# A change to a kernel

A Trainium2 kernel in raw Bass. Each change is traced through the code before it is run; then its result is given, and at the end why.

## The inputs

From the reference program:

~~~python
D_MODEL = 1024
BATCH = 1
SEQ = 256
DEPTH = 2
DEC_BATCH = 8
DEC_SEQ = 8
PAST_LEN = 1024
PAGE_SIZE = 128
N_A = DEPTH // 2
N_B = DEPTH - N_A
HEAD_DIM = 64
H_A = D_MODEL // HEAD_DIM
H_B = D_MODEL // HEAD_DIM
D_FF = ((8 * D_MODEL // 3 + 255) // 256) * 256
LORA_W = 64
LORA_A = 64
LORA_V = 32
LORA_G = 128
ATTN_BLOCK = 128
RMS_EPS = 1e-6
LNX_EPS = 64e-5
kernel_name = 'rwkv7_fox_yoco_macaron_step'
~~~

The reference program's inputs, by name, type and shape:

~~~text
x_prompt: float32 [1, 256, 1024]
x_sample: float32 [8, 8, 1024]
cache_k: float32 [80, 128, 16, 64]
cache_v: float32 [80, 128, 16, 64]
cache_logf: float32 [80, 128, 16]
state_wkv: float32 [1, 8, 16, 64, 64]
state_shift: float32 [1, 8, 1024]
page_table: int32 [8, 8]
ffn_norm: float32 [2, 2, 1024]
ffn_w_in: float32 [2, 2, 1024, 5632]
ffn_w_out: float32 [2, 2, 2816, 1024]
mix_norm: float32 [2, 1024]
rw_mu: float32 [1, 6, 1024]
rw_w_rkv: float32 [1, 3, 1024, 1024]
rw_w0: float32 [1, 1024]
rw_w1: float32 [1, 1024, 64]
rw_w2: float32 [1, 64, 1024]
rw_a0: float32 [1, 1024]
rw_a1: float32 [1, 1024, 64]
rw_a2: float32 [1, 64, 1024]
rw_v0: float32 [0, 1024]
rw_v1: float32 [0, 1024, 32]
rw_v2: float32 [0, 32, 1024]
rw_g1: float32 [1, 1024, 128]
rw_g2: float32 [1, 128, 1024]
rw_k_k: float32 [1, 1024]
rw_k_a: float32 [1, 1024]
rw_r_k: float32 [1, 16, 64]
rw_lnx_w: float32 [1, 1024]
rw_lnx_b: float32 [1, 1024]
rw_w_o: float32 [1, 1024, 1024]
kv_norm: float32 [1024]
w_kv: float32 [1024, 2048]
k_norm: float32 [64]
w_f: float32 [1024, 16]
b_f: float32 [16]
fox_w_q: float32 [1, 1024, 1024]
fox_q_norm: float32 [1, 64]
fox_w_o: float32 [1, 1024, 1024]
~~~

## The kernel

This version passes the check below. Parts that the changes do not touch are left out, as marked.

~~~python
from contextlib import ExitStack
import numpy as np
import concourse.bass as bass
from concourse import mybir
P = 128
D = 1024
DT = D // P
TP, BS, TS = 256, 8, 64
T = TP + TS
QS = TS // BS
H, HD = 16, 64
HP = H // 2
FF = 2816
# ... lines 14 to 16 left out
C = 64
# ... lines 18 to 20 left out
SLOTS = 4
# ... lines 22 to 33 left out
    first, owner = {}, []
    def add(name, n, who="d"):
        first[name] = len(owner)
# ... lines 37 to 137 left out
def plan_slabs():
    slabs, first_slab, low_rank, count = [], {}, {}, [0] * SLOTS
# ... lines 140 to 169 left out
def const_arrays():
# ... lines 171 to 202 left out
    part, hd = i % C // H, i % H
# ... lines 204 to 219 left out
def build(nc, A, O):
    first, owner = plan_tiles()
# ... lines 222 to 225 left out
    freed = {"d": [0], "a": [0]}
# ... lines 227 to 235 left out
    slabs, first_slab, low_rank = plan_slabs()
    norms = ["ffn0", "mix0", "ffn1", "kv", "mix1", "ffn3"]
    split_norms = ["ffn0", "ffn1", "kv", "ffn2", "mix1", "ffn3"]
    with ExitStack() as ctx:
# ... lines 240 to 242 left out
        def S(name):
            if name not in sems:
                sems[name] = ctx.enter_context(nc.semaphore(name))
            return sems[name]
        TW = DT * T
# ... lines 248 to 259 left out
        root, rs = (x[:, 0:T] for x in s_pr)
        pt_sb = sb("pt_sb", [1, BS * PAGES], I32)
        ps = ctx.enter_context(nc.psum_tensor("ps", [P, 8, 512], F32))
# ... lines 263 to 273 left out
        def prm(name, m, row=0):
            r = row_of[name] + row * DT + m
            return par[:, r // P, r % P:r % P + 1]
# ... lines 277 to 302 left out
        xn_hi, xn_lo = feat(arena_r[:, o_xh:o_xh + TW]), feat(xn_r[:, :])
# ... lines 304 to 309 left out
        tile_done = S("tile_done")
        dve_freed = S("dve_freed_bank")
        act_freed = S("act_freed_bank")
        def bank(t, n=512, rows_=P):
            return ps[0:rows_, t % 8, 0:n]
        w_in = A["ffn_w_in"].rearrange("l s k m -> (l s) k m")
        w_out = A["ffn_w_out"].rearrange("l s k m -> (l s) k m")
        def cols(w, k0, k1, c0, n):
            return w[k0 * P:k1 * P, c0:c0 + n].rearrange("(k p) m -> p k m", p=P)
# ... lines 319 to 322 left out
        def slab(slot, k, n=256):
            return slot_(slot)[:, 0:k * n].rearrange("p (k m) -> p k m", k=k)
        def part(s, hi):
            slot, k, _ = slabs[s]
            return slot_(slot, True)[:, hi * SLAB:hi * SLAB + k * 256].rearrange("p (k m) -> p k m", k=k)
        def raw(s):
            return slab(slabs[s][0], slabs[s][1])
# ... lines 330 to 430 left out
        TURNED, OWN = slice(256, 384), slice(384, 384 + TS)
# ... lines 432 to 435 left out
        turn_at = {turned: n for n, turned in enumerate(turn_list)}
        def turn_bank(b, j, half):
            return PAGE_BANKS[(2 * turn_at[b, j] + half) % 4]
# ... lines 439 to 445 left out
        def _(sp):
            free_at = [None] * SLOTS
            def load(slot, pieces, frees):
                if free_at[slot]:
                    sp.wait_ge(*free_at[slot])
                for dst, src in pieces:
                    sp.dma_start(dst, src).then_inc(S(f"slab{slot}"), 16)
                free_at[slot] = frees
            def free_after(s, sem, value):
                free_at[slabs[s][0]] = (sem, value)
            def load_slab(s, src):
                load(slabs[s][0], [(raw(s), src)], None)
            def load_dense(name):
                for q in range(4):
                    s = first_slab[name] + q
                    load_slab(s, cols(dense[name], 0, DT, 256 * q, 256))
                    free_after(s, tile_done, tl(name, 2 * q + 1) + 1)
            def load_ffn(n, between=None):
# ... lines 464 to 472 stand in the diff
                        src = w[:, bass.ds(i * 512 + (j // 2 * 256 + j % 2 * FF), 256)]
                        slot = slabs[s0 + j][0]
                        sp.dma_start(slab(slot, DT), src.rearrange("(k p) m -> p k m", p=P)
                                     ).then_inc(S(f"slab{slot}"), 16)
                for j in range(4):
                    free_after(s0 + j, tile_done, base + 32 + 2 * j + 2)
                for j in range(2):
                    load_slab(s0 + 20 + j, cols(w, 0, DT, 2560 + j * FF, 256))
                    free_after(s0 + 20 + j, tile_done, base + 40 + 2 * j + 2)
                for mp in range(4):
                    for s3 in range(3):
                        s = first_slab[f"down{n}"] + 3 * mp + s3
                        k0, k1 = 8 * s3, min(8 * s3 + 8, FT)
                        load_slab(s, cols(w_out[n], k0, k1, 256 * mp, 256))
                        if s3 < 2:
                            free_after(s, S("down_slab_used"), 8 * n + 2 * mp + s3 + 1)
                        else:
                            free_after(s, tile_done, first[f"down{n}"] + 2 * mp + 2)
# ... lines 491 to 497 stand in the diff
                sp.dma_start(const[:, FIRST_CONST:], A["const"][:, FIRST_CONST:]).then_inc(S("consts_in"), 16)
                sp.dma_start(arena[0:BS, 6 * TW:6 * TW + D], A["state_shift"][0]).then_inc(S("shift_in"), 16)
                sp.dma_start(w_f, A["w_f"].rearrange("(k p) n -> p k n", p=P)).then_inc(S("wf_in"), 16)
                sp.dma_start(b_f[0:H, :], A["b_f"].rearrange("(h a) -> h a", a=1)).then_inc(S("wf_in"), 16)
                sp.dma_start(pt_sb[:, :], A["page_table"].rearrange("(a b) n -> a (b n)", a=1)).then_inc(S("pt_in"), 16)
            load_ffn(0, other_consts)
            load(LORA, [(wa1[:, :, 0:64], A["rw_w1"][0].rearrange("(k p) m -> p k m", p=P)),
                        (wa1[:, :, 64:128], A["rw_a1"][0].rearrange("(k p) m -> p k m", p=P)),
                        (wa2[0:HD, :], A["rw_w2"][0]), (wa2[HD:P, :], A["rw_a2"][0])],
                 (tile_done, first["wa2"] + 2 * DT))
            sp.dma_start(g1, A["rw_g1"][0].rearrange("(k p) m -> p k m", p=P)).then_inc(S("gate_in"), 16)
            sp.dma_start(g2, A["rw_g2"][0]).then_inc(S("gate_in"), 16)
            for name in "krv":
                load_dense(name)
            load_slab(first_slab["wo"], cols(dense["wo"], 0, DT, 0, 256))
            def store_states(p):
                sp.wait_ge(act_freed, freed["a"][first[f"SS{p}"] + 2])
                sp.dma_start(O["wkv_sample"][0, :, 2 * p:2 * p + 2, :, :].rearrange("b e i j -> (e i) b j"),
                             state_out[p % 3].rearrange("p (b j) -> p b j", b=BS)).then_inc(S(f"state_out{p % 3}"), 16)
            free_at[0] = (dve_freed, freed["d"][first[f"Y{CHUNKS - 1}"] + 2])
# ... lines 518 to 520 left out
            for q in range(1, 3):
                s = first_slab["wo"] + q
                load_slab(s, cols(dense["wo"], 0, DT, 256 * q, 256))
# ... lines 524 to 530 left out
            load_slab(s, cols(dense["wo"], 0, DT, 768, 256))
# ... lines 532 to 537 left out
            sp.wait_ge(S("pt_in"), 16)
            def page_of(b, j):
                G = b * PAGES + j
                return sp.value_load(pt_sb[0:1, G:G + 1], min_val=0, max_val=A["cache_k"].shape[0] - 1)
            def load_k(b, j):
                G = b * PAGES + j
                if G >= K_BUFFERS:
                    sp.wait_ge(S("page_turned"), G - K_BUFFERS + 1)
                sp.dma_start(k_page(b, j), A["cache_k"][bass.ds(page_of(b, j), 1)].rearrange("a t h d -> (a t) (h d)")
                             ).then_inc(k_page_in(b, j)[0], 16)
            def load_v(b, j):
                if b:
                    sp.wait_ge(S("v_page_free"), (b - 1) * PAGES + j + 1)
                sp.dma_start(v_page(j), A["cache_v"][bass.ds(page_of(b, j), 1)].rearrange("a t h d -> (a t) (h d)")
                             ).then_inc(S(f"v_page{j}"), 16)
            sp.wait_ge(tile_done, first["down2"] + DT)
            for j in range(PAGES - 1):
                load_v(0, j)
            for q in range(3):
                sp.wait_ge(tile_done, first["q"] + 2 * q + 2)
                for j in range(4 * q, 4 * q + 4):
                    load_k(j // PAGES, j % PAGES)
            sp.wait_ge(S("page_space"), 1)
# ... lines 561 to 583 left out
            for i in range(6):
                t, g, j = first["y"] + i, i % 3, i // 3
                sp.wait_ge(*((act_freed, freed["a"][t + 1]) if i % 2 else (dve_freed, freed["d"][t + 1])))
                dst = O["y_prompt"][0, g * P:(g + 1) * P] if g < 2 else O["y_sample"].rearrange("b t d -> (b t) d")
                sp.dma_start(dst[:, j * 512:(j + 1) * 512], y_tok[0:P if g < 2 else TS, g, j * 512:(j + 1) * 512]
                             ).then_inc(S("y_stored"), 16)
            sp.wait_ge(S("y_stored"), 96)
        @block.tensor
        def _(pe):
            def begin(t):
                if t >= 8:
                    who = owner[t - 8]
                    pe.wait_ge({"d": dve_freed, "a": act_freed}[who], freed[who][t - 7])
            def end(mm):
                mm.then_inc(tile_done, 1)
            def split(s):
                pe.wait_ge(S("w_lo"), s + 1)
            def mm3(out, s, k, mt, x_hi, x_lo, first_, last):
                cs = slice(mt * P, (mt + 1) * P)
                pe.matmul(out, part(s, 1)[:, k, cs], x_hi, start=first_, stop=False)
                pe.matmul(out, part(s, 1)[:, k, cs], x_lo, start=False, stop=False)
                return pe.matmul(out, part(s, 0)[:, k, cs], x_hi, start=False, stop=last)
            def dve_done(t):
                pe.wait_ge(dve_freed, freed["d"][t + 1])
            def act_done(t):
                pe.wait_ge(act_freed, freed["a"][t + 1])
            def norm(name):
                t = first["norm_" + name]
                begin(t)
                pe.wait_ge(S("squares"), norms.index(name) + 1)
                end(pe.matmul(bank(t, T), ones, root[:, :], start=True, stop=True))
            def gemm(name, x_hi, x_lo, ready=None, norm_name=None, parts=range(4)):
                for q in parts:
# ... lines 617 to 620 left out
                        (k, mt) for mt in range(2) for k in range(DT)]
                    for k, mt in order:
                        if k == 0:
                            begin(t + mt)
                        if ready and q == mt == 0:
                            if norm_name and k == DT - 1:
                                norm(norm_name)
                            pe.wait_ge(ready[0], ready[1] + k + 1)
                        mm = mm3(bank(t + mt, T), s, k, mt, x_hi[:, k, :], x_lo[:, k, :], k == 0, k == DT - 1)
                        if k == DT - 1:
# ... lines 631 to 641 stand in the diff
                        if stop and k == DT - 1 and j == mt == 0:
                            norm("ffn0")
                        mm = pe.matmul(ps[:, (base + mt) % 8, 0:T], part(j, s_hi)[:, k, mt * P:(mt + 1) * P], x[:, k, :],
                                       start=start and k == 0, stop=stop and k == DT - 1)
                        if stop and k == DT - 1:
# ... lines 647 to 656 stand in the diff
                one_pass(1, 1, low)
                pe.wait_ge(S("w_lo"), 2)
                one_pass(1, 0, high, stop=True)
            def ffn(n):
                name = f"ffn{n}"
                base, s0 = first[f"up{n}"], first_slab[f"up{n}"]
                d0 = freed["d"][base]
                xr = xn_ready(name)
                def up(j, k, mt):
                    mm = mm3(ps[:, (base + 2 * j + mt) % 8, 0:T], s0 + j % 4, k, mt, x_hi[name][:, k, :],
# ... lines 667 to 669 left out
                for j in range(4):
# ... lines 671 to 674 left out
                    split(s0 + j)
                    order = [(k, mt) for k in range(DT) for mt in range(2)] if j == 0 else [
                        (k, mt) for mt in range(2) for k in range(DT)]
                    for k, mt in order:
                        if k == 0:
                            begin(base + 2 * j + mt)
# ... lines 681 to 685 left out
                with pe.Fori(1, 5) as i:
                    for j in range(4):
                        pe.wait_ge(S("w_lo"), i * 4 + (s0 + j + 1))
                        order = [(k, mt) for k in range(DT) for mt in range(2)] if j == 0 else [
                            (k, mt) for mt in range(2) for k in range(DT)]
                        for k, mt in order:
                            if k == 0:
                                pe.wait_ge(dve_freed, i * 8 + (d0 + 2 * j + mt - 7))
                            up(j, k, mt)
                for j in (20, 21):
                    split(s0 + j)
                    for mt in range(2):
                        begin(base + 2 * j + mt)
# ... lines 699 to 701 left out
                for mp in range(4):
                    for s3 in range(3):
# ... lines 704 to 706 left out
                        for mt in range(2):
                            t = down + 2 * mp + mt
                            if s3 == 0:
                                begin(t)
                            for k in range(k0, k1):
                                if mp == mt == 0:
                                    pe.wait_ge(S("hid_split"), FT * n + k + 1)
                                mm = mm3(bank(t, T), s, k - k0, mt, hid_hi[:, k, :], hid_lo[:, k, :],
                                         k == 0, k == FT - 1)
                            if s3 == 2:
                                end(mm)
# ... lines 718 to 729 stand in the diff
                t = first["x"] + m
                end(pe.transpose(ps[:, t % 8, TP:T], xt[0:TS, 2, m * P:(m + 1) * P], ident[0:TS, 0:TS]))
            ffn(0)
            t = first["norm_mix0"]
            begin(t)
            pe.wait_ge(S("squares"), norms.index("mix0") + 1)
            for g, c0 in enumerate((0, P, T - P)):
                mm = pe.matmul(ps[:, t % 8, g:g + 1], root[:, c0:c0 + P], ones[:, 0:1], start=True, stop=True)
            end(mm)
# ... lines 739 to 741 left out
            begin(t)
# ... lines 743 to 747 left out
            begin(t)
# ... lines 749 to 755 left out
            begin(t)
            pe.wait_ge(S(f"slab{LORA}"), low_rank[1])
# ... lines 758 to 770 left out
            for m in range(DT):
                for e, pr in enumerate((slice(0, HD), slice(HD, P))):
                    t = first["wa2"] + 2 * m + e
                    begin(t)
# ... lines 775 to 777 left out
            for j in range(2):
                t = first["shift_out"] + j
                begin(t)
# ... lines 781 to 784 left out
            def head_sums(name, src, ready):
                for m in range(DT):
                    t = first[name] + m
                    begin(t)
                    pe.wait_ge(ready, m + 1)
                    end(pe.matmul(bank(t, T), pair, src[:, m, :], start=True, stop=True))
            def head_totals(name, src, ready, parts=1, ms=range(DT)):
# ... lines 792 to 794 left out
                for m in ms:
                    pe.wait_ge(ready, m + 1)
# ... lines 797 to 1145 left out
            def turn_space(b, j, half):
                n = turn_at[b, j]
                if n >= 2:
                    pe.wait_ge(S("turned_dve" if half else "turned_act"), n - 1)
# ... lines 1150 to 1161 left out
            def turn_probabilities(b):
                for half in range(2):
                    pe.wait_ge(S("p_row"), b * 3 + 2 * half + 1)
# ... lines 1165 to 1329 left out
        def _(act):
            def filled(t):
                act.wait_ge(tile_done, t + 1)
            def hi(s):
                slot, k, value = slabs[s]
                act.wait_ge(S(f"slab{slot}"), value)
                act.activation(part(s, 1), raw(s), ACT.Copy).then_inc(S("w_hi"), 1)
# ... lines 1337 to 1343 left out
            def high(name, m):
                act.activation(x_hi[name][:, m, :], h[:, m, :], ACT.Copy, scale=prm(*gain[name][:1], m, gain[name][1])
                               ).then_inc(S("xn_hi"), 1)
            def next_input(name, src, m):
                act.wait_ge(dve_freed, freed["d"][first[src] + m + 1])
# ... lines 1349 to 1351 left out
            def root_mean(name):
                t = first["norm_" + name]
                filled(t)
                act.activation(root[:, :], bank(t, T), ACT.Sqrt, bias=eps, scale=1.0 / D).then_inc(act_freed, 1)
            def gemm(name, norm_next=None):
                for q in range(4):
                    hi(first_slab[name] + q + 2)
# ... lines 1359 to 1361 left out
            def ffn(n):
                base, s0 = first[f"up{n}"], first_slab[f"up{n}"]
                d0 = freed["d"][base]
                def ups(i):
                    for j in range(4):
                        slot, _, value = slabs[s0 + j + 2]
                        act.wait_ge(S(f"slab{slot}"), i * 16 + value)
                        act.activation(part(s0 + j + 2, 1), raw(s0 + j + 2), ACT.Copy).then_inc(S("w_hi"), 1)
                        if i is peeled and j == 0 and n != 2:
                            root_mean(f"ffn{n}")
                        for mt in range(2):
                            if j % 2 == 0:
                                act.wait_ge(dve_freed, i * 8 + (d0 + 2 * j + mt + 1))
                                act.activation(sg[:, j + mt, :], sg[:, j + mt, :], ACT.Silu
                                               ).then_inc(S("silu_ready"), 1)
                            else:
                                act.wait_ge(dve_freed, i * 8 + (d0 + 2 * j + mt + 1))
                                f = 2 * (j // 2) + mt
                                act.activation(hid_hi[:, bass.ds(i * 4 + f, 1), :], hid[:, bass.ds(i * 4 + f, 1), :],
                                               ACT.Copy).then_inc(S("hid_hi"), 1)
# ... lines 1382 to 1385 left out
                for j in range(2):
                    hi(s0 + 22 + j)
                    for mt in range(2):
                        if j == 0:
                            act.wait_ge(dve_freed, d0 + 40 + mt + 1)
                            act.activation(sg[:, mt, :], sg[:, mt, :], ACT.Silu).then_inc(S("silu_ready"), 1)
                        else:
                            act.wait_ge(dve_freed, d0 + 42 + mt + 1)
                            act.activation(hid_hi[:, 20 + mt, :], hid[:, 20 + mt, :], ACT.Copy
                                           ).then_inc(S("hid_hi"), 1)
                for mp in range(4):
                    for s3 in range(3):
                        s = first_slab[f"down{n}"] + 3 * mp + s3 + 2
                        if s < len(slabs) and (n, mp, s3) != (0, 3, 2):
                            hi(s)
                    if n < 3:
                        for m in (2 * mp, 2 * mp + 1):
                            next_input(("mix0", "kv", "mix1")[n], f"down{n}", m)
                        if n == 0 and mp == 2:
# ... lines 1405 to 1415 stand in the diff
            ffn(0)
            t = first["norm_mix0"]
            filled(t)
            act.activation(rms_col, bank(t, 3), ACT.Sqrt, bias=eps, scale=1.0 / D).then_inc(act_freed, 1)
            hi(first_slab["k"] + 1)
            def high_inputs(name):
                for m in range(DT):
                    act.wait_ge(S("xs_raw"), mixes.index(name) * DT + m + 1)
                    act.activation(xs_hi[name][:, m, :], A_(mix_buf[name])[:, m, :], ACT.Copy).then_inc(S("xs_hi"), 1)
            high_inputs("k")
            filled(first["wa1"])
            act.activation(root[0:HD, :], bank(first["wa1"], T, HD), ACT.Tanh)
            act.activation(root[HD:P, :], ps[HD:P, first["wa1"] % 8, 0:T], ACT.Copy).then_inc(act_freed, 1)
            hi(first_slab["k"] + 2)
            for m in range(DT):
                for e, (out, bias) in enumerate(((A_(6), "rw_w0"), (A_(7), "rw_a0"))):
                    t = first["wa2"] + 2 * m + e
                    filled(t)
                    act.activation(out[:, m, :], bank(t, T), ACT.Sigmoid, bias=prm(bias, m)).then_inc(act_freed, 1)
            high_inputs("r")
            for q in range(3, 6):
                hi(first_slab["k"] + q)
            for m in range(DT):
                act.wait_ge(dve_freed, freed["d"][tl("k", m) + 1])
                act.activation(chunks(A_(10)[:, m, :]), Km[m], ACT.Square, scale=prm("rw_k_k", m)
                               ).then_inc(S("kk_sq"), 1)
            high_inputs("v")
            def r_out(q):
                for m in (2 * q, 2 * q + 1):
                    filled(tl("r", m))
                    act.activation(Rf[:, m, :], bank(tl("r", m), T), ACT.Copy).then_inc(act_freed, 1)
            hi(first_slab["r"] + 2)
            act.wait_ge(dve_freed, freed["d"][first["kk_norm"] + 1])
            act.activation(root[:, :], rs[:, :], ACT.Sqrt).then_inc(S("kk_root"), 1)
            act.wait_ge(S("shift_stored"), 32)
            r_out(0)
            hi(first_slab["r"] + 3)
            r_out(1)
            hi(first_slab["r"] + 4)
            r_out(2)
            r_out(3)
            hi(first_slab["r"] + 5)
            for m in range(DT):
                act.activation(Bm[m], chunks(A_(7)[:, m, :]), ACT.Identity, scale=prm("rw_k_a", m),
                               bias=omka[:, m:m + 1]).then_inc(S("k_scale"), 1)
            act.wait_ge(S("decay_sums"), 1)
            act.activation(A_(10), A_(9), ACT.Exp, scale=-DECAY).then_inc(S("decays"), 1)
            act.activation(A_(6), A_(6), ACT.Exp, scale=-DECAY).then_inc(S("decays"), 1)
            act.wait_ge(S("decays"), 2)
            act.activation(A_(9), A_(9), ACT.Exp, scale=DECAY).then_inc(S("decays"), 1)
            hi(first_slab["v"] + 2)
            hi(first_slab["v"] + 3)
# ... lines 1468 to 1504 left out
            def copy_removal_products(c):
# ... lines 1506 to 1510 left out
                for hf in range(2):
                    for e in range(2):
                        act.wait_ge(dve_freed, freed["d"][first[f"G{'ab'[hf]}{c}"] + e + 1])
# ... lines 1514 to 1517 left out
            def centred(c):
# ... lines 1519 to 1522 left out
                act.activation(chunk(Yf, c), yc, ACT.Copy).then_inc(act_freed, 1)
# ... lines 1524 to 1527 left out
            def affine(c, m0=0, m1=DT):
                act.wait_ge(S("y_scaled"), 4 * c + 4)
                for m in range(m0, m1):
                    act.activation(chunk(Yf, c)[:, m, :], chunk(Yf, c)[:, m, :], ACT.Identity,
                                   scale=prm("rw_lnx_w", m), bias=prm("rw_lnx_b", m)).then_inc(S("y_affine"), 1)
            def wo_high(c):
                act.wait_ge(S("wo_raw"), c + 1)
                act.activation(chunk(AR_(3), c), chunk(Yf, c), ACT.Copy).then_inc(S("wo_hi"), 1)
# ... lines 1536 to 1562 left out
            for m in range(DT):
                filled(first["g2"] + m)
                act.activation(gf[:, m, :], bank(first["g2"] + m, T), ACT.Copy).then_inc(act_freed, 1)
# ... lines 1566 to 1592 left out
            for p in range(HP):
                if p >= 3:
                    act.wait_ge(S(f"state_out{p % 3}"), 16 * (p // 3))
                for g in range(2):
                    t = first[f"SS{p}"] + g
                    filled(t)
                    act.activation(state_out[p % 3][:, g * 256:(g + 1) * 256], bank(t, 256), ACT.Copy).then_inc(act_freed, 1)
# ... lines 1600 to 1611 left out
            act.wait_ge(dve_freed, freed["d"][first["wo"] + DT])
            act.activation(wf_hi, w_f, ACT.Copy).then_inc(S("wf_hi"), 1)
            ffn(1)
            def head_roots(name, src_name, src, dst, sq_sem, norm_name, ahead=4, out=None):
                for q in range(4):
# ... lines 1617 to 1620 left out
                    for m in (2 * q, 2 * q + 1):
                        act.wait_ge(dve_freed, freed["d"][first[src_name] + m + 1])
# ... lines 1623 to 1625 left out
                act.activation(to, bank(first[name], to.shape[1]), ACT.Sqrt, bias=eps,
                               scale=1.0 / HD).then_inc(act_freed, 1)
# ... lines 1628 to 1634 left out
            for g, n in ((0, P), (1, P), (2, TS)):
                for j in range(2):
                    t = first["v_tok"] + 2 * g + j
                    filled(t)
                    act.activation(v_tok[0:n, g, j * 512:(j + 1) * 512], bank(t, 512, n), ACT.Copy).then_inc(act_freed, 1)
# ... lines 1640 to 1654 left out
            def probability_copy(b):
                act.wait_ge(S("p_turned"), b + 1)
                act.activation(p_T[:, 0:4, :], ps[:, turn_bank(b, PAGES, 0), :].rearrange("p (g c) -> p g c", g=4),
                               ACT.Copy).then_inc(S("turned_act"), 1)
            def fox_columns(hd):
                act.wait_ge(S("fox_turned"), hd + 1)
                act.activation(pT[:, hd % 2, :], ps[:, FOX, 0:3 * P], ACT.Copy).then_inc(S("fox_pT"), 1)
# ... lines 1662 to 1668 left out
            def out_high(m):
                act.wait_ge(S("fox_out"), m + 1)
                act.activation(oT_hi[:, m, 0:TP], oT[:, m, 0:TP], ACT.Copy).then_inc(S("o_hi"), 1)
            def past_forget(b, half):
# ... lines 1673 to 1676 left out
                elif not half:
                    act.wait_ge(dve_freed, freed["d"][first["q"] + DT])
# ... lines 1679 to 1724 left out
            act.activation(oT_hi[:, :, TP:T], oT[:, :, TP:T], ACT.Copy).then_inc(S("o_hi"), 1)
            gemm("fo", "ffn3")
            ffn(3)
            for i in (1, 3, 5):
# ... lines 1729 to 1731 left out
                act.activation(y_tok[0:n, g, j * 512:(j + 1) * 512], bank(t, 512, n), ACT.Copy).then_inc(act_freed, 1)
        @block.vector
        def _(dve):
# ... lines 1735 to 1739 left out
            def filled(t):
                dve.wait_ge(tile_done, t + 1)
            def free(ins, n=1):
                ins.then_inc(dve_freed, n)
            TT, TS_, STT, CP = dve.tensor_tensor, dve.tensor_scalar, dve.scalar_tensor_tensor, dve.tensor_copy
            def low(out, x, high):
                return TT(out, x, high.bitcast(F32), ALU.subtract)
            def lo(s):
                dve.wait_ge(S("w_hi"), s + 1)
                low(part(s, 0), raw(s), part(s, 1)).then_inc(S("w_lo"), 1)
            def inverse_root(name):
                t = first["norm_" + name]
                dve.wait_ge(act_freed, freed["a"][t + 1])
                link(dve.reciprocal(rs[:, :], root[:, :]))
            def low_input(name, m):
                dve.wait_ge(S("xn_hi"), split_norms.index(name) * DT + m + 1)
                STT(x_lo[name][:, m, :], h[:, m, :], prm(gain[name][0], m, gain[name][1]),
                    x_hi[name][:, m, :].bitcast(F32), ALU.mult, ALU.subtract).then_inc(S("xn_split"), 1)
# ... lines 1758 to 1773 left out
            def mixer_norm(param):
                dve.wait_ge(act_freed, freed["a"][first["norm_mix0"] + 1])
# ... lines 1776 to 1784 left out
                dve.sem_inc(dve_freed, 1)
            def ffn(n):
                base, s0 = first[f"up{n}"], first_slab[f"up{n}"]
                def ups(i):
                    for j in range(4):
                        dve.wait_ge(S("w_hi"), i * 4 + (s0 + j + 3))
                        low(part(s0 + j + 2, 0), raw(s0 + j + 2), part(s0 + j + 2, 1)).then_inc(S("w_lo"), 1)
                        if i is peeled and j == 0 and n != 2:
                            inverse_root(f"ffn{n}")
                        if j % 2 == 0:
                            for mt in range(2):
                                dve.wait_ge(tile_done, i * 8 + (base + 2 * j + mt + 1))
                                b_ = (base + 2 * j + mt) % 8
                                free(TT(sg[:, j + mt, :], ps[:, b_, 0:T], rs[:, :], ALU.mult))
                            continue
                        dve.wait_ge(S("silu_ready"), i * 4 + (n * FT + j + 1))
                        for mt in range(2):
                            f = 2 * (j // 2) + mt
                            TT(sg[:, f, :], sg[:, f, :], rs[:, :], ALU.mult).then_inc(S("gate_scaled"), 1)
# ... lines 1804 to 1810 left out
                        for mt in range(2):
                            f = 2 * (j // 2) + mt
                            dve.wait_ge(S("hid_hi"), i * 4 + (n * FT + f + 1))
                            low(hid_lo[:, bass.ds(i * 4 + f, 1), :], hid[:, bass.ds(i * 4 + f, 1), :],
# ... lines 1815 to 1819 left out
                lo(s0 + 22)
                for mt in range(2):
                    filled(base + 40 + mt)
                    free(TT(sg[:, mt, :], bank(base + 40 + mt, T), rs[:, :], ALU.mult))
                lo(s0 + 23)
                dve.wait_ge(S("silu_ready"), n * FT + FT)
                for mt in range(2):
                    TT(sg[:, mt, :], sg[:, mt, :], rs[:, :], ALU.mult).then_inc(S("gate_scaled"), 1)
# ... lines 1828 to 1831 left out
                for mt in range(2):
                    dve.wait_ge(S("hid_hi"), n * FT + 20 + mt + 1)
                    low(hid_lo[:, 20 + mt, :], hid[:, 20 + mt, :], hid_hi[:, 20 + mt, :]).then_inc(S("hid_split"), 1)
                following = ("mix0", "kv", "mix1", None)[n]
                for mp in range(4):
                    for s3 in range(3):
                        s = first_slab[f"down{n}"] + 3 * mp + s3 + 2
                        if s < len(slabs) and (mp, s3) != (3, 2):
                            lo(s)
                    for m in (2 * mp, 2 * mp + 1):
                        if m == DT - 2 and following in gain:
                            lo(first_slab[f"down{n}"] + 13)
                        filled(first[f"down{n}"] + m)
                        free(STT(h[:, m, :], bank(first[f"down{n}"] + m, T), 0.5, h[:, m, :], ALU.mult, ALU.add))
                        if following and 0 < m < DT - 1:
                            next_input(following, m - 1)
                if following in gain:
                    low_input(following, DT - 2)
                    low_input(following, DT - 1)
# ... lines 1851 to 1868 stand in the diff
            ffn(0)
            mixer_norm("mix_norm")
            xs_sample = xn[:, :, TP:T].rearrange("p m (b t) -> p m b t", b=BS)
            df = A_(0)
            df_s = df[:, :, TP:T].rearrange("p m (b t) -> p m b t", b=BS)
            for ms in (slice(0, 4), slice(4, DT)):
                TT(df[:, ms, 1:TP], xn[:, ms, 0:TP - 1], xn[:, ms, 1:TP], ALU.subtract)
                TS_(df[:, ms, 0:1], xn[:, ms, 0:1], -1.0, None, ALU.mult)
                TT(df_s[:, ms, :, 1:QS], xs_sample[:, ms, :, 0:QS - 1], xs_sample[:, ms, :, 1:QS], ALU.subtract)
                TT(df_s[:, ms, :, 0], shT[:, ms, :], xs_sample[:, ms, :, 0], ALU.subtract).then_inc(S("df_ready"), 1)
            def mixed(name, row, m, dst):
                return STT(dst[:, m, :], df[:, m, :], prm("rw_mu", m, mix_row[row]), xn[:, m, :], ALU.mult, ALU.add)
            def mixed_low(name, m):
                dve.wait_ge(S("xs_hi"), mixes.index(name) * DT + m + 1)
                x = mix_buf[name]
                low(AR_(x)[:, m, :], A_(x)[:, m, :], xs_hi[name][:, m, :]).then_inc(S("xs_split"), 1)
# ... lines 1885 to 1897 left out
            def head_rn(name, root_, rn):
                dve.wait_ge(act_freed, freed["a"][first[name] + 1])
                dve.reciprocal(rn, root_).then_inc(S("rn_ready"), 1)
            def copy_out(name, dst, ahead=4, between=(), norm_name=None):
                def banks(q):
                    for m in (2 * q, 2 * q + 1):
                        t = tl(name, m)
                        filled(t)
                        if norm_name:
                            free(TT(dst[:, m, :], bank(t, T), rs[:, :], ALU.mult))
                        else:
                            free(CP(dst[:, m, :], bank(t, T)))
                for q in range(4):
                    if name in first_slab and q < ahead:
                        lo(first_slab[name] + q + 2)
                    if norm_name and q == 0 and name != "vv":
                        inverse_root(norm_name)
                    if q < len(between):
                        between[q]()
# ... lines 1917 to 1957 left out
            dve.reciprocal(rs[:, :], root[:, :]).then_inc(S("rn_ready"), 1)
# ... lines 1959 to 1974 left out
            dve.wait_ge(dve_freed, freed["d"][first["kk_rep"] + DT])
# ... lines 1976 to 2000 left out
            dve.wait_ge(act_freed, freed["a"][tl("r", DT - 1) + 1])
# ... lines 2002 to 2041 left out
            def inverse_deviation(c):
                dve.wait_ge(act_freed, freed["a"][first[f"var{c}"] + 1])
                dve.reciprocal(rn_, rn_).then_inc(S("y_rn"), 1)
            def scaled(c):
# ... lines 2046 to 2050 left out
                dve.wait_ge(dve_freed, freed["d"][first[f"rep{c}"] + 4])
# ... lines 2052 to 2057 left out
            def wo_low(c):
                dve.wait_ge(S("wo_hi"), c + 1)
                low(chunk(AR_(9), c), chunk(Yf, c), chunk(AR_(3), c)).then_inc(S("wo_split"), 1)
# ... lines 2061 to 2066 left out
            def inverse(c):
# ... lines 2068 to 2070 left out
                for lv in lvs:
# ... lines 2072 to 2079 left out
                    dve.wait_ge(dve_freed, freed["d"][first[f"DDT{c}_{lv}"] + 2])
# ... lines 2081 to 2090 left out
                if c == 1:
                    dve.wait_ge(act_freed, freed["a"][first["g2"] + DT])
# ... lines 2093 to 2101 left out
            for c in range(CHUNKS):
# ... lines 2103 to 2118 left out
                if sample:
                    for hf in range(2):
# ... lines 2121 to 2123 left out
                        dve.wait_ge(act_freed, freed["a"][first[f"own_state{hf}"] + 2])
# ... lines 2125 to 2169 left out
            low(wf_lo, w_f, wf_hi).then_inc(S("wf_split"), 1)
# ... lines 2171 to 2176 left out
            def logf_start():
# ... lines 2178 to 2180 left out
                dve.wait_ge(dve_freed, freed["d"][t + 1])
# ... lines 2182 to 2225 left out
            dve.wait_ge(dve_freed, freed["d"][t + 1])
            dve.sem_inc(S("logf_tok_ready"), 1)
            ffn(2)
            def past_copies():
# ... lines 2230 to 2244 left out
                dve.wait_ge(dve_freed, freed["d"][t + 1])
# ... lines 2246 to 2282 left out
            dve.wait_ge(dve_freed, freed["d"][first["q_rep"] + DT])
# ... lines 2284 to 2301 left out
            def out_low(m):
                dve.wait_ge(S("o_hi"), m + 1)
                low(oT_lo[:, m, 0:TP], oT[:, m, 0:TP], oT_hi[:, m, 0:TP]).then_inc(S("o_split"), 1)
# ... lines 2305 to 2347 left out
            dve.wait_ge(dve_freed, freed["d"][first["q_rep"] + DT])
# ... lines 2349 to 2398 left out
            low(oT_lo[:, :, TP:T], oT[:, :, TP:T], oT_hi[:, :, TP:T]).then_inc(S("o_split"), 1)
# ... lines 2400 to 2402 left out
            dve.wait_ge(dve_freed, freed["d"][first["down3"] + DT])
# ... lines 2404 to 2409 left out
        def _(pool):
            pool.wait_ge(S("param_in"), 16)
            pool.wait_ge(S(f"slab{LORA}"), low_rank[1])
# ... lines 2413 to 2417 left out
            pool.wait_ge(dve_freed, freed["d"][first["shift_out"] + 2])
# ... lines 2419 to 2421 left out
            def state_in_(b):
                if b >= 2:
                    pool.wait_ge(tile_done, first[f"state_in{b // 2 - 1}"] + b % 2 + 1)
                pool.dma_start(state_in[b % 2][0:HD, :].rearrange("p (g j) -> p g j", g=H),
                               A["state_wkv"][0, b].rearrange("g i j -> i g j")).then_inc(S(f"state_in{b % 2}"), 16)
# ... lines 2427 to 2429 left out
            def joins(c, lvs):
                pool.wait_ge(S("LR1_ready"), c + 1)
                for lv in lvs:
                    k = join_count[c, lv]
                    if k >= 2:
                        before = next(x for x in join_count if join_count[x] == k - 2)
                        pool.wait_ge(tile_done, first[f"Z{before[0]}_{before[1]}"] + 2)
# ... lines 2437 to 2445 left out
            pool.wait_ge(dve_freed, freed["d"][first["wkv_prompt"] + 2])
# ... lines 2447 to 2453 left out
            pool.wait_ge(act_freed, freed["a"][first[f"tokK{CHUNKS - 1}"] + 1])
# ... lines 2455 to 2459 left out
            for name, src in (("v", v_tok), ("k", k_tok)):
                for g in range(3):
                    t = first[name + "_tok"] + 2 * g + 2
                    pool.wait_ge(*((dve_freed, freed["d"][t]) if name == "k" else (act_freed, freed["a"][t])))
# ... lines 2464 to 2498 left out
def kernel(**inputs):
# ... lines 2500 to 2502 left out
    arrays, A, O = {}, {}, {}
# ... lines 2504 to 2507 left out
    for name, a in given.items():
        arrays["in_" + name] = a
        A[name] = nc.dram_tensor("in_" + name, a.shape, mybir.dt.from_np(a.dtype), kind="ExternalInput").ap()
    for name, shape in _OUTS:
        O[name] = nc.dram_tensor("out_" + name, shape, F32, kind="ExternalOutput").ap()
# ... lines 2513 to 2515 left out
~~~

## The check

Each version is built for the chip and then run in the instruction-level simulator with its race detector on. The run must end, and the outputs must be finite and agree with the reference within bounds. A version can fail by a data race, a semaphore race, a deadlock, NaN or inf, wrong values, a read of memory that it has not written, or a refusal by the build. The simulator fills memory that was never written with NaN and refuses most reads of bytes that still belong to an earlier tile.

## Change 1, to the kernel above

~~~diff
--- before.py
+++ after.py
@@ -464,9 +464,13 @@
                 base, s0 = first[f"up{n}"], first_slab[f"up{n}"]
                 w = w_in[n]
                 for j in range(4):
-                    if j == 2 and between:
-                        between()
-                    load_slab(s0 + j, cols(w, 0, DT, j // 2 * 256 + j % 2 * FF, 256))
+                    if n == j == 0:
+                        sp.dma_start(raw(0)[:, 0:4], cols(w, 0, 4, 0, 256)).then_inc(S("first_half"), 16)
+                        load(slabs[0][0], [(raw(0)[:, 4:8], cols(w, 4, 8, 0, 256))], None)
+                    else:
+                        load_slab(s0 + j, cols(w, 0, DT, j // 2 * 256 + j % 2 * FF, 256))
+                if between:
+                    between()
                 with sp.Fori(1, 5) as i:
                     for j in range(4):
                         sp.wait_ge(tile_done, i * 8 + (base - 8 + 2 * j + 2))
@@ -491,7 +495,7 @@
             xt = arena[:, 3 * TW:3 * TW + 3 * D].rearrange("p (g d) -> p g d", g=3)
             sp.dma_start(const[:, 0:FIRST_CONST], A["const"][:, 0:FIRST_CONST]).then_inc(S("const_in"), 16)
             for g in range(2):
-                sp.dma_start(xt[:, g, :], A["x_prompt"][0, g * P:(g + 1) * P, :]).then_inc(S("x_in"), 16)
+                sp.dma_start(xt[:, g, :], A["x_prompt"][0, g * P:(g + 1) * P, :]).then_inc(S(f"x_in{g}"), 16)
             sp.dma_start(xt[0:TS, 2, :], A["x_sample"].rearrange("b t d -> (b t) d")).then_inc(S("xs_in"), 16)
             sp.dma_start(par_f[:, 0:rows], A["params"]).then_inc(S("param_in"), 16)
             def other_consts():
@@ -631,11 +635,13 @@
                             end(mm)
             def xn_ready(name):
                 return S("xn_split"), split_norms.index(name) * DT
-            def one_pass(j, s_hi, x, ready=None, start=False, stop=False):
+            def one_pass(j, s_hi, x, ready=None, start=False, stop=False, second=None):
                 base = first["up0"] + 2 * j
                 for k in range(DT):
                     if ready:
                         pe.wait_ge(S(ready), k + 1)
+                    if k == 4 and second:
+                        pe.wait_ge(S(second), 1)
                     for mt in range(2):
                         if start and k == 0:
                             begin(base + mt)
@@ -647,10 +653,10 @@
                             end(mm)
             def first_slabs():
                 high, low = x_hi["ffn0"], x_lo["ffn0"]
-                pe.wait_ge(S("w_hi"), 1)
-                one_pass(0, 1, high, "xn_hi", start=True)
-                pe.wait_ge(S("w_lo"), 1)
-                one_pass(0, 0, high)
+                pe.wait_ge(S("first_hi"), 1)
+                one_pass(0, 1, high, "xn_hi", start=True, second="w_hi")
+                pe.wait_ge(S("first_lo"), 1)
+                one_pass(0, 0, high, second="w_lo")
                 pe.wait_ge(S("w_hi"), 2)
                 one_pass(1, 1, high, start=True)
                 one_pass(0, 1, low, "xn_split", stop=True)
@@ -718,12 +724,16 @@
                         if s3 < 2:
                             mm.then_inc(S("down_slab_used"), 1)
             xt = arena[:, 3 * TW:3 * TW + 3 * D].rearrange("p (g d) -> p g d", g=3)
+            pe.wait_ge(S("warm_ready"), 1)
+            for _ in range(10):
+                pe.matmul(ps[:, 0, 0:P], rs[:, 0:P], rs[:, 0:P], start=True, stop=True)
             pe.wait_ge(S("const_in"), 16)
-            pe.wait_ge(S("x_in"), 32)
-            for m in range(DT):
-                t = first["x"] + m
-                begin(t)
-                for g in range(2):
+            for g in range(2):
+                pe.wait_ge(S(f"x_in{g}"), 16)
+                for m in range(DT):
+                    t = first["x"] + m
+                    if g == 0:
+                        begin(t)
                     pe.transpose(ps[:, t % 8, g * P:(g + 1) * P], xt[:, g, m * P:(m + 1) * P], ident)
             pe.wait_ge(S("xs_in"), 16)
             for m in range(DT):
@@ -1405,11 +1415,19 @@
                             act.activation(fstat[:, 0, 0:1], eps, ACT.Sqrt)
             act.wait_ge(S("eps_ready"), 2)
             act.activation(fstat[:, 0, 0:1], eps, ACT.Sqrt)
-            hi(0)
-            act.wait_ge(S("param_in"), 16)
-            for m in range(DT):
+            def first_high(m):
                 act.wait_ge(dve_freed, freed["d"][first["x"] + m + 1])
                 high("ffn0", m)
+            act.wait_ge(S("param_in"), 16)
+            first_high(0)
+            first_high(1)
+            act.wait_ge(S("first_half"), 16)
+            act.activation(part(0, 1)[:, 0:4], raw(0)[:, 0:4], ACT.Copy).then_inc(S("first_hi"), 1)
+            first_high(2)
+            act.wait_ge(S(f"slab{slabs[0][0]}"), 16)
+            act.activation(part(0, 1)[:, 4:8], raw(0)[:, 4:8], ACT.Copy).then_inc(S("w_hi"), 1)
+            for m in range(3, DT):
+                first_high(m)
             hi(1)
             for m in range(DT):
                 square("ffn0", m)
@@ -1851,18 +1869,22 @@
                 if following:
                     add_square(following, DT - 2)
                     add_square(following, DT - 1)
+            dve.memset(rs[:, 0:P], 1.0).then_inc(S("warm_ready"), 1)
             dve.memset(eps, RMS_EPS).then_inc(S("eps_ready"), 1)
             dve.memset(eps_ln, LNX_EPS).then_inc(S("eps_ready"), 1)
             for m in range(DT):
                 filled(first["x"] + m)
                 free(CP(h[:, m, :], bank(first["x"] + m, T)))
+            for half, (ready, done) in enumerate((("first_hi", "first_lo"), ("w_hi", "w_lo"))):
+                k = slice(4 * half, 4 * half + 4)
+                dve.wait_ge(S(ready), 1)
+                low(part(0, 0)[:, k], raw(0)[:, k], part(0, 1)[:, k]).then_inc(S(done), 1)
+            dve.wait_ge(dve_freed, freed["d"][first["x"] + DT])
+            for m in range(DT):
+                low_input("ffn0", m)
             dve.wait_ge(S("param_in"), 16)
             link(TS_(omka, par[:, row_of["rw_k_a"] // P, row_of["rw_k_a"] % P:row_of["rw_k_a"] % P + DT],
                      -1.0, 1.0, ALU.mult, ALU.add))
-            dve.wait_ge(dve_freed, freed["d"][first["x"] + DT])
-            lo(0)
-            for m in range(DT):
-                low_input("ffn0", m)
             for m in range(DT):
                 add_square("ffn0", m)
             lo(1)
~~~

### Trace

1. Hunks in order.
   - SP, `load_ffn`: slab 0 of ffn 0 is loaded in two halves. The first half signals `first_half`, the second `slab0`. `between()` moves after all four slabs.
   - SP: `x_in` splits into `x_in0` and `x_in1`.
   - PE, `one_pass`: gains `second`, a wait at k == 4. `first_slabs` waits `first_hi`/`first_lo`, then `w_hi`/`w_lo`.
   - PE: ten warm matmuls go from `rs` into bank 0 behind `warm_ready`. The x transposes are reordered with g outermost.
   - ACT: `hi(0)` is replaced by two half copies interleaved with `first_high(m)`.
   - DVE: a memset of `rs[:, 0:P]` is added, `lo(0)` becomes two halves, and the `param_in` wait and `omka` move after `low_input`.

2. Does the guard `n == j == 0` select only one load? For n=0, j=0 it is true. For n=0, j=1..3 and for every n≥1 it is false. `raw(0)[:, 0:4]` is [128,4,256], and `cols(w, 0, 4, 0, 256)` gives rows 0..511 as [128,4,256]. The second half uses k 4..8, rows 512..1023. Both match the old tile, whose j=0 column start was 0.

3. Do the `slab0` counts shift? The list given to `load` has one pair, so `slab0` still rises by 16 once, and every later `value` in `slabs` holds. The first half has its own semaphore, so no value of either can be filled by the other DMA. The full 16 on each means that half has landed, as the Trainium skill's DMA page states.

4. `between()` holds five plain DMA issues and no wait. It now follows slabs 2 and 3 but still precedes `Fori(1, 5)`, whose first wait is `tile_done` ≥ base+2. Nothing printed that leads to up tiles 0 and 1 waits on `consts_in`, `shift_in`, `wf_in` or `pt_in`. Delay only, no cycle.

5. ACT by hand: `eps_ready` ≥ 2, `param_in`, then `first_high(0)` and `first_high(1)`, which need the DVE copies of x tiles 0 and 1. Next come `first_half` ≥ 16 and the copy of raw 0:4 (`first_hi`=1), `first_high(2)`, `slab0` ≥ 16 and the copy of raw 4:8 (`w_hi`=1). m=3..7 follow, bringing `xn_hi` to 8, then `hi(1)` gives `w_hi`=2. The totals equal the old ones: eight `xn_hi`, one `w_hi` for slab 0.

6. DVE by hand: three memsets and eight copies, each behind `filled`. Then `first_hi` ≥ 1 and low on 0:4 (`first_lo`=1), followed by `w_hi` ≥ 1 and low on 4:8 (`w_lo`=1). The later `lo(1)` gives 2. ACT never needs a DVE result beyond the x copies to reach `w_hi`=1, and DVE issues all copies first. No cycle between the two.

7. Is the low part in place over raw? `part(s, 0)` starts at offset 0 of the slot, as `raw` does, so `low(part(0, 0)[:, k], raw(0)[:, k], ...)` overwrites raw. ACT's read of that half must be complete: `first_hi` and `w_hi` sit on those very activations. The first-half write touches k 0..3, while the second DMA writes and ACT's second copy reads k 4..7. `part(0, 1)` lies at SLAB onward. Disjoint or ordered throughout.

8. PE: `one_pass(0, 1, high, "xn_hi", start=True, second="w_hi")`. k=0 waits `first_hi` and `xn_hi` ≥ 1; k=3 needs only the first half. k=4 waits `w_hi` ≥ 1 before reading `part(0,1)[:, 4]`; k=7 is covered. The low pass has `first_lo` for k 0..3 and `w_lo` from 4. Then `w_hi` ≥ 2 for slab 1 and `w_lo` ≥ 2 later, as before. Start flags and the final stop are unaltered, and `tile_done` for the two slab 0 tiles fires only in the last pass over slab 0. So the Fori reload at `base+2` comes after every reader of both halves.

9. `low_input` reads `prm(...)`, and its own `param_in` wait now comes later. Is that read ordered behind the parameter DMA? `low_input` waits on `xn_hi` ≥ m+1, raised by an ACT activation issued after `act.wait_ge(S("param_in"), 16)`. DMA, ACT, DVE is a full chain. The read of `h` still has the wait `freed["d"][first["x"] + DT]` just before the loop. `omka` still has its own `param_in` wait ahead of it.

10. Who writes `rs[:, 0:P]` before the warm matmuls? The DVE memset with `warm_ready`, and PE waits for 1. Both operands are 128×128 from SBUF, and the output is 128 fp32 columns of bank 0, within one bank. Dtype: DVE reads `rs` and `root` with no bitcast, whereas rounded tensors are bitcast to F32 first, so `rs` is plain fp32 on both sides.

11. Can a later write of `rs` race with those reads? `inverse_root` waits for ACT's root, which waits on `tile_done` of the norm matmul, later on PE. The PSUM and TensorE pages say matmuls complete in program order. Other uses of `rs` in left-out square helpers cannot be seen, though `square("ffn0", m)` follows the x tiles on ACT in any case, and those follow the warm matmuls on PE.

12. Bank 0 after the warm-up: the matmuls set written bits on columns 0..127, and the x transpose for m=0 writes there next. Would it add? An fp32 transpose obeys its flag. The flag is the builder's default for `pe.transpose`, and the Trainium skill does not say what that default is. The printed calls pass none for banks that cycle mod 8, including the x tiles, whose bits the PSUM page says are left set after `nrt_init`. A default without the clear would have added onto stale contents already. The warm matmul carries `start=True` and leaves nothing open.

13. Transpose order: g=0 waits `x_in0` and writes columns 0..127 of banks 0..7; g=1 waits `x_in1` and writes 128..255. The sample pass then writes 256..319 and signals `end`. DVE's copy of bank m waits `filled(m)`, raised by that last write, after which PE leaves the bank. No bank is shared at once. `begin(t)` for t below 8 waits for nothing, so running it only at g == 0 loses nothing.

14. New names: `first_half`, `x_in0`, `x_in1`, `first_hi`, `first_lo` and `warm_ready` add six and drop one. The total count is not visible. Each has one producer, and no wait on plain `x_in` remains in the printed lines.

15. Weighing: every split wait has a matching increment and the totals are kept. The riskiest new access is DVE's in-place low over half of raw slab 0 while the other half is still arriving, closed by `dve.wait_ge(S(ready), 1)` together with the disjoint k slices. Next is the parameter read moved ahead of its wait, closed by the `xn_hi` chain. Residual risk lies in the transpose default and the hidden semaphore total. The forecast is a pass.

Verdict before the run: it passes the check (chance of passing: 90 in 100).

### Result

The version passed the check. It also gave the right result on a Trainium2 chip.

## Why change 1 passed

A near version failed with a data race:

~~~text
PsumBankConflict: PSUM bank conflict (core 0): Activation READ(ps) and the earlier DVE READ(ps) both use PSUM bank 0, partitions 0-31, and nothing orders them: the earlier instruction is DVE instruction #4 and engine Activation is only synchronized with DVE instructions through #3.
Prior Instruction I-15537 : DVE TensorCopy wait:S[tile_done]>=1 out=[dt.float32@h_set:[[2560, 128], [1, 320]]] in=[dt.float32@ps_set:[[4096, 128], [1, 320]]]  update:S[dve_freed_bank]++1
[cut]
~~~

From that version to this one:

~~~diff
--- before.py
+++ after.py
@@ -640,5 +640,5 @@
                 for k in range(DT):
                     if ready:
-                        pe.wait_ge(S(ready), max(k + 1, 2 if start else 0))
+                        pe.wait_ge(S(ready), k + 1)
                     if k == 4 and second:
                         pe.wait_ge(S(second), 1)
@@ -1417,7 +1417,6 @@
             act.activation(fstat[:, 0, 0:1], eps, ACT.Sqrt)
             def first_high(m):
-                filled(first["x"] + m)
-                act.activation(xn_hi[:, m, :], bank(first["x"] + m, T), ACT.Copy, scale=prm("ffn_norm", m)
-                               ).then_inc(S("xn_hi"), 1)
+                act.wait_ge(dve_freed, freed["d"][first["x"] + m + 1])
+                high("ffn0", m)
             act.wait_ge(S("param_in"), 16)
             first_high(0)
@@ -1431,5 +1430,4 @@
                 first_high(m)
             hi(1)
-            act.wait_ge(dve_freed, freed["d"][first["x"] + DT])
             for m in range(DT):
                 square("ffn0", m)
~~~

The easiest place to break was the first input to ACT. `first_high(m)` waits for `freed["d"][first["x"] + m + 1]` on `dve_freed`, then `high("ffn0", m)` reads `h`, the SBUF copy. DVE is thus the only engine that reads the x banks, and ACT follows each copy.

The near version had ACT wait `filled(first["x"] + m)` and read `bank(first["x"] + m, T)` itself. DVE's `free(CP(h[:, m, :], bank(first["x"] + m, T)))` waits on the same `tile_done`, so both engines could read one bank together. The message fits: DVE instruction #4 is the copy behind `tile_done` >= 1, after three memsets, and ACT was ordered only through #3, which `eps_ready` >= 2 covers. The rule is in the PSUM page and the message: two engines may not touch one bank and quadrant unordered, two reads included.

The rest of the change holds too. The half slabs use k 0..3 and 4..7. Each in-place subtraction follows ACT's read through `first_hi` or `w_hi`, and PE waits for `w_hi` or `w_lo` at k == 4.

The trace in hindsight. The forecast was right. Steps 5 and 13 carry the deciding facts: ACT needs the DVE copies, and PE leaves a bank before DVE reads it. Neither asked whether ACT might read the bank, and step 15 ranked the half-slab overlap as riskiest.

Step 6 is false in "ACT never needs a DVE result beyond the x copies": ACT also waits `eps_ready` >= 2, from two DVE memsets. They come first in DVE's order, so the finding of no cycle stands.

Step 12 rested on a guess about the transpose flag, step 14 on an unseen semaphore total, and step 11 on left-out helpers. The build and simulator pass settles the total, and shows no fault from the other two there; the correct chip result supports the flag for that run.

To carry over. When a change hands a PSUM tile to consumers on ACT and DVE, list every engine that reads that bank and find the semaphore ordering each pair, since two reads behind the same `tile_done` wait still conflict.
